# A change to a kernel

A Trainium2 kernel in raw Bass. Each change is traced through the code before it is run; then its result is given, and at the end why.

## The inputs

From the reference program:

~~~python
D_MODEL = 1024
BATCH = 1
SEQ = 512
DEPTH = 1
DEC_BATCH = 8
DEC_SEQ = 4
PAST_LEN = 4096
PAGE_SIZE = 128
HEAD_DIM = 64
Q_BLOCK = 128
NSA_HEADS = 8
NSA_KV_GROUPS = 2
NSA_HPG = NSA_HEADS // NSA_KV_GROUPS
CMP_LEN = 32
CMP_STRIDE = 16
CMP_HIDDEN = 2 * HEAD_DIM
SLC_LEN = 64
SLC_TOPN = 16
SLC_Q_BLOCK = 64
NSA_WIN = 512
FORCE_BONUS = 1.0e4
RWKV_HEADS = 8
RWKV_W = RWKV_HEADS * HEAD_DIM
R_DECAY = 64
R_ICLR = 64
R_GATE = 128
SHIFT_W = 3 * RWKV_W + R_DECAY + R_ICLR + R_GATE
GN_EPS = 64e-5
DIL_CONFIGS = ((128, 1), (512, 4), (2048, 16))
DIL_HPG = 4
DIL_HEADS = DIL_HPG * len(DIL_CONFIGS)
DIL_W = DIL_HEADS * HEAD_DIM
FF_HIDDEN = -(-8 * D_MODEL // (3 * 256)) * 256
NSA_Q = NSA_HEADS * HEAD_DIM
NSA_KV = 2 * NSA_KV_GROUPS * HEAD_DIM
NSA_GATE = 3 * NSA_HEADS
IN_SPLITS = (NSA_Q, NSA_KV, NSA_KV, NSA_KV, NSA_GATE, SHIFT_W, DIL_W, DIL_W, DIL_W, 3 * D_MODEL)
IN_W = sum(IN_SPLITS)
DEEPNORM_ALPHA = (2 * DEPTH) ** 0.25
DEEPNORM_BETA = (8 * DEPTH) ** -0.25
~~~

The reference program's inputs, by name, type and shape:

~~~text
x_prompt: float32 [1, 512, 1024]
x_sample: float32 [8, 4, 1024]
cache_nsa_cmp: float32 [1, 320, 2, 2, 128, 64]
cache_nsa_slc: float32 [1, 320, 2, 2, 128, 64]
cache_nsa_win: float32 [1, 8, 2, 2, 512, 64]
state_rwkv: float32 [1, 8, 8, 64, 64]
state_rwkv_shift: float32 [1, 8, 1, 1792]
cache_dil0: float32 [1, 8, 2, 4, 128, 64]
cache_dil1: float32 [1, 8, 2, 4, 512, 64]
cache_dil2: float32 [1, 8, 2, 4, 2048, 64]
page_table: int32 [8, 32]
c_prompt: float32 [1, 1024]
c_sample: float32 [8, 1024]
w_ada: float32 [1, 1024, 6144]
b_ada: float32 [1, 6144]
w_in: float32 [1, 1024, 8472]
phi_w1: float32 [1, 2, 32, 64, 128]
phi_pe: float32 [1, 2, 32, 64]
phi_w2: float32 [1, 2, 128, 64]
rw_mu: float32 [1, 1792]
rw_w0: float32 [1, 512]
rw_w2: float32 [1, 64, 512]
rw_a0: float32 [1, 512]
rw_a2: float32 [1, 64, 512]
rw_g2: float32 [1, 128, 512]
rw_kk: float32 [1, 512]
rw_ka: float32 [1, 512]
rw_rk: float32 [1, 8, 64]
rw_gn_g: float32 [1, 512]
rw_gn_b: float32 [1, 512]
w_br_a: float32 [1, 512, 1024]
w_br_b: float32 [1, 512, 1024]
w_br_c: float32 [1, 256, 1024]
w_o: float32 [1, 1024, 1024]
ln1_g: float32 [1, 1024]
ln1_b: float32 [1, 1024]
ln2_g: float32 [1, 1024]
ln2_b: float32 [1, 1024]
w_ffn1: float32 [1, 1024, 5632]
w_ffn2: float32 [1, 2816, 1024]
~~~

## The kernel

This version passes the check below. Parts that the changes do not touch are left out, as marked.

~~~python
import math
from contextlib import ExitStack
import numpy as np
import concourse.bass as bass
from concourse import mybir
P = 128
D = 1024
KD = D // P
SEQ = 512
DB, DT = 8, 4
NS = DB * DT
NT = SEQ + NS
HN = NT // 2
HD = 64
# ... lines 15 to 20 left out
FF = 2816
# ... lines 22 to 26 left out
NC_P = (SEQ - 32) // 16 + 1
NC_S = (PAST + DT - 32) // 16 + 1
# ... lines 29 to 66 left out
        self.eng, self.sem, self.n = eng, sem, 0
# ... lines 68 to 88 left out
        sem, sb, ps = (f(nc, ctx, "ada") for f in (sem_maker, sb_maker, ps_maker))
# ... lines 90 to 98 left out
        loaded = sem("loaded")
# ... lines 100 to 126 left out
            def _(act):
                act.wait_ge(loaded, NLOAD)
                nc.scalar.activation(c9[:, :], c9[:, :], ACT.Silu).then_inc(silu, 1)
# ... lines 130 to 187 left out
def split_high(eng, hi, x):
    return eng.tensor_copy(hi, x)
def split_low(eng, lo, x, hi):
    return eng.tensor_tensor(lo, x, hi.bitcast(F32), ALU.subtract)
# ... lines 192 to 197 left out
def in_projection(nc, a, m):
# ... lines 199 to 201 left out
    with ExitStack() as ctx:
        sem, sb, ps = (f(nc, ctx, "inp") for f in (sem_maker, sb_maker, ps_maker))
# ... lines 204 to 209 left out
        hsplit, wsplit, ch, done, evac, stored = sem("hsplit"), sem("wsplit"), sem("ch"), sem("done"), sem("evac"), [sem(f"st{i}") for i in range(4)]
        last = {g: n for n, (g, *_) in enumerate(tiles)}
        w_r = a["w_in"][0].rearrange("(k p) n -> p k n", p=P)
        with nc.Block() as block:
            @block.sync
            def _(sp):
                for g, (c, n, _) in enumerate(groups):
                    if g >= NW:
                        sp.wait_ge(wsplit, last[g - NW] + 1)
                    sp.dma_start(w[:, g % NW, :, 0:n], w_r[:, :, c:c + n]).then_inc(wl[g % NW], 16)
            @block.tensor
            def _(pe):
                for n, (g, j, t, rows) in enumerate(tiles):
                    pe.wait_ge(wsplit, n + 1)
                    if n >= 4:
                        pe.wait_ge(evac, n - 3)
                    for k in range(KD):
                        if n == 0:
                            pe.wait_ge(hsplit, k + 1)
                        i = split_product(pe, acc[0:rows, n % 4], (wh[:, n % 3, k, 0:rows], wl_[:, n % 3, k, 0:rows]),
                                          (hh[:, k], hl[:, k]), k == 0, k == KD - 1)
                    i.then_inc(done, 1)
            @block.vector
            def _(dve):
                c = Chain(dve, ch)
                for k in range(KD):
                    c(split_high(dve, hh[:, k], m["hT"][:, k]))
                    split_low(dve, hl[:, k], m["hT"][:, k], hh[:, k]).then_inc(hsplit, 1)
                for n, (g, j, t, rows) in enumerate(tiles):
                    if j == 0:
                        dve.wait_ge(wl[g % NW], 16 * (g // NW + 1))
                    if n >= 3:
                        dve.wait_ge(done, n - 2)
                    x = w[:, g % NW, :, j * P:j * P + rows]
                    c(split_high(dve, wh[:, n % 3, :, 0:rows], x))
                    split_low(dve, wl_[:, n % 3, :, 0:rows], x, wh[:, n % 3, :, 0:rows]).then_inc(wsplit, 1)
            @block.scalar
            def _(act):
                for n, (g, j, t, rows) in enumerate(tiles):
                    act.wait_ge(done, n + 1)
                    if n >= 4:
                        act.wait_ge(stored[n % 4], 16 * (n // 4))
                    nc.scalar.activation(halves(o[0:rows, n % 4, :]), acc[0:rows, n % 4, :, 0:HN], ACT.Copy).then_inc(evac, 1)
                    act.wait_ge(evac, n + 1)
                    act.dma_start(a["PT"][t * P:t * P + rows, :], o[0:rows, n % 4, :]).then_inc(stored[n % 4], 16)
                for s in range(4):
                    act.wait_ge(stored[s], 16 * len(range(s, len(tiles), 4)))
def token_major(nc, a, m):
    fgroups = [(i, min(4, len(TM_TILES) - i)) for i in range(0, len(TM_TILES), 4)]
    work = [(t, i, n) for t in range(5) for i, n in fgroups]
    with ExitStack() as ctx:
        sem, sb, ps = (f(nc, ctx, "tok") for f in (sem_maker, sb_maker, ps_maker))
# ... lines 262 to 269 left out
        loaded, turned, kept, pturned, pkept, sig = (
            sem(s) for s in ("loaded", "turned", "kept", "pturned", "pkept", "sig"))
        out = m["shift_rows_out"]
        rows = lambda t: P if t < 4 else NS
        with nc.Block() as block:
            @block.sync
            def _(sp):
                for i, t in enumerate(TM_TILES):
                    sp.dma_start(ft[:, i, :], a["PT"][t * P:(t + 1) * P, :]).then_inc(loaded, 16)
                t = TILE0["pb"] * P
                sp.dma_start(pt[:, :, :], a["PT"][t:t + SHIFT_W, SEQ - 1:NT].rearrange("(n p) t -> p n t", p=P)).then_inc(loaded, 16)
                t = TILE0["ga"] * P
                sp.dma_start(gt[:, :], a["PT"][t:t + 24, :]).then_inc(loaded, 16)
# ... lines 283 to 301 left out
            def _(dve):
                dve.wait_ge(pturned, 1)
                dve.tensor_copy(gate[:, 0:4, :], pp[:, 0, 0:P].rearrange("p (t c) -> p t c", t=4)[:, :, 0:24])
                dve.tensor_copy(gate[0:NS, 4, :], pp[0:NS, 0, P:P + 24]).then_inc(pkept, 1)
                for g in range(4):
                    n = min(512, SHIFT_W - g * 512)
                    dve.wait_ge(pturned, g + 2)
                    dve.tensor_copy(pbs[:, g * 512:g * 512 + n], pp[0:NS + 1, (g + 1) % 4, 0:n]).then_inc(pkept, 1)
                for w, (t, i0, n) in enumerate(work):
                    dve.wait_ge(turned, w + 1)
                    dve.tensor_copy(tok[0:rows(t), t, i0 * P:(i0 + n) * P], tp[0:rows(t), w % 4, 0:n * P]).then_inc(kept, 1)
            @block.scalar
            def _(act):
# ... lines 315 to 327 left out
                for t in range(5):
                    act.dma_start(a["TM"][t * P:t * P + rows(t), :], tok[0:rows(t), t, :]).then_inc(out, 16)
                n_out += 5
                act.wait_ge(out, 16 * n_out)
def new_cache_rows(sp, a, out):
    n = 0
    TM = a["TM"]
# ... lines 335 to 338 left out
    for g, (win, _) in enumerate(DIL):
# ... lines 340 to 344 left out
    for b in range(DB):
        rows = TM[SEQ + b * DT:SEQ + (b + 1) * DT]
        for name, col in (("cmp", 0), ("slc", 256), ("win", 512)):
            o = a[f"o_{name}_s"][0, b]
            w = o.shape[2]
            sp.dma_start(o.rearrange("v g t d -> t (v g) d")[w - DT:w],
                         rows[:, col:col + 256].rearrange("t (c d) -> t c d", d=HD)).then_inc(out, 16)
            n += 1
        for g, (win, _) in enumerate(DIL):
            for v in range(2):
                col = TM_COL["kc" if v == 0 else "vc"] + g * 256
                sp.dma_start(a[f"o_dil{g}_s"][0, b, v].rearrange("h t d -> t h d")[win - DT:win],
                             rows[:, col:col + 256].rearrange("t (c d) -> t c d", d=HD)).then_inc(out, 16)
# ... lines 358 to 360 left out
def shift_caches(sp, a, copied):
    n = 0
    for name, w, heads, cut in (("win", 512, 4, 4), ("dil0", 128, 8, 1), ("dil1", 512, 8, 4), ("dil2", 2048, 8, 28)):
        src = a["cache_nsa_win" if name == "win" else f"cache_{name}"][0].rearrange("b v h t d -> (b v h) (t d)")
        dst = a[f"o_{name}_s"][0].rearrange("b v h t d -> (b v h) (t d)")
        src, dst = src[:, DT * HD:], dst[:, 0:(w - DT) * HD]
        sp.dma_start(dst.rearrange("r (c n) -> r c n", c=cut), src.rearrange("r (c n) -> r c n", c=cut)).then_inc(copied, 16)
# ... lines 368 to 380 left out
        sem, sb, ps = (f(nc, ctx, "rw") for f in (sem_maker, sb_maker, ps_maker))
# ... lines 382 to 392 left out
def rwkv_elementwise(nc, a, m, pb, xm, cum, masks, gam, kk, kp, bb, r, k, v, gate, bonus):
    prm = m["prm"]
    with ExitStack() as ctx:
        sem, sb, ps = (f(nc, ctx, "rwe") for f in (sem_maker, sb_maker, ps_maker))
# ... lines 397 to 406 left out
        loaded, sht, ch, ach, z_in, z, zout, sqr, kkn, kkn2, bin_, bsum, exps, dqt, dqc, stored, cums, cumd, vdone, xmd = (sem(s) for s in (
            "loaded", "sht", "ch", "ach", "z_in", "z", "zout", "sqr", "kkn", "kkn2", "bin", "bsum", "exps", "dqt", "dqc", "stored", "cums", "cumd", "vdone", "xmd"))
        with nc.Block() as block:
            @block.sync
            def _(sp):
                t = TILE0["pb"] * P
                sp.dma_start(pb[:, :, :], a["PT"][t:t + SHIFT_W, :].rearrange("(n p) t -> p n t", p=P)).then_inc(loaded, 16)
                sp.dma_start(shs[:, :], a["state_rwkv_shift"][0].rearrange("b o w -> (b o) w")).then_inc(loaded, 16)
                sp.dma_start(w2[0:64, :], a["rw_w2"][0]).then_inc(loaded, 16)
                sp.dma_start(w2[64:128, :], a["rw_a2"][0]).then_inc(loaded, 16)
                sp.dma_start(g2[:, :], a["rw_g2"][0]).then_inc(loaded, 16)
                sp.dma_start(masks[:, :, :], a["c_masks"].rearrange("l p q -> p l q")).then_inc(loaded, 16)
                sp.wait_ge(dqc, 6)
                sp.dma_start(a["DQ"], dq[:, :, :]).then_inc(stored, 16)
                sp.wait_ge(stored, 16)
# ... lines 422 to 452 left out
            def _(act):
# ... lines 454 to 456 left out
                for n in range(12):
                    which, t = n // 4, n % 4
                    act.wait_ge(z, n + 1)
                    src = acc[:, n % 4, :, 0:HN]
# ... lines 461 to 528 left out
class SampleRecurrence:
    HR = HD // 2
    HH = HR // 2
    def __init__(self, nc, a, m, pb, xm, sem, sb):
        self.a, self.out = a, m["sample_state_out"]
        flat = lambda x: x.rearrange("p n t -> p (n t)")
        self.S = flat(m["oaT"][:, :, :])[:, 0:self.HR * HD].rearrange("p (i j) -> p i j", j=HD)
# ... lines 536 to 543 left out
        self.loaded, self.ch, self.done, self.back = (sem(s) for s in ("sloaded", "sch", "sdone", "sback"))
        self.n_loads = 0
    def load(self, sp):
        st, HR = self.a["state_rwkv"][0].rearrange("b h i j -> (b h) i j"), self.HR
        for ih in range(2):
            sp.dma_start(self.S[ih * 64:ih * 64 + 64], st[:, ih * HR:(ih + 1) * HR, :]).then_inc(self.loaded, 16)
            for b in range(DB):
                p0 = ih * 64 + b * 8
                rows = self.a["DQ"][b * DT:(b + 1) * DT]
                for t in range(DT):
                    sp.dma_start(self.q[t][p0:p0 + 8], rows[t, 0:5].rearrange("q (h d) -> h q d", h=8)).then_inc(self.loaded, 16)
                sp.dma_start(self.vs[p0:p0 + 8], rows[:, 5, :].rearrange("t (h d) -> h t d", h=8)[:, :, ih * HR:(ih + 1) * HR]).then_inc(self.loaded, 16)
        self.n_loads = 2 + 2 * DB * (DT + 1)
    def step(self, pool, c, t):
# ... lines 558 to 576 left out
        if t == DT - 1:
            pool.sem_inc(self.done, 1)
# ... lines 579 to 595 left out
def rwkv_chunks(nc, a, m, pb, xm, kk, kp, bb, r, k, v, cum, masks, gam):
    NL = 6
    STRICT, INCL, LOW0 = 6, 7, 8
    with ExitStack() as ctx:
        sem, sb, ps = (f(nc, ctx, "rwc") for f in (sem_maker, sb_maker, ps_maker))
# ... lines 601 to 610 left out
        S = sb("S", [P, 4, HD])
# ... lines 612 to 621 left out
        ch, turned, tkept, prod, pkept, lvx, xk, lvy, lvk, masked, x1, x1k, u, uk, od, ok, sd, sk, fin, fink, s0, akd, akk, osp, oadd = (
            sem(s) for s in ("ch", "turned", "tkept", "prod", "pkept", "lvx", "xk", "lvy", "lvk", "masked", "x1", "x1k",
# ... lines 624 to 626 left out
        at = lambda h: (slice((h % 2) * 64, (h % 2) * 64 + 64), h // 2)
# ... lines 628 to 630 left out
        with nc.Block() as block:
            @block.sync
            def _(sp):
                sample.load(sp)
                new_cache_rows(sp, a, m["token_rows_out"])
                shift_caches(sp, a, m["copied"])
                sample.store(sp)
            @block.tensor
            def _(pe):
                for n, src in enumerate((bb, kp, v)):
                    for t in range(4):
                        w = n * 4 + t
                        if w >= 4:
                            pe.wait_ge(tkept, w - 3)
# ... lines 645 to 648 left out
                pe.wait_ge(tkept, 12)
# ... lines 650 to 728 left out
            def _(pool):
                c = Chain(pool, sample.ch)
                pool.memset(S[:, :, :], 0.0).then_inc(s0, 1)
                for t in range(DT):
                    sample.step(pool, c, t)
            @block.vector
            def _(dve):
                c_ = Chain(dve, ch)
                for n, dst in enumerate((bt, kt, vt)):
                    for t in range(4):
                        w = n * 4 + t
                        dve.wait_ge(turned, w + 1)
                        dve.tensor_copy(dst[:, t, :], pp[:, w % 4 // 2, w % 2]).then_inc(tkept, 1)
                mask = lambda n: masks[:, n:n + 1, :].to_broadcast([P, 8, P])
                eye = m["ident"][:, :].unsqueeze(1).to_broadcast([P, 8, P])
                for t in range(5):
# ... lines 745 to 778 left out
                    for c in (2 * s, 2 * s + 1):
                        cb = slice((c % 2) * 64, (c % 2) * 64 + 64)
# ... lines 781 to 799 left out
            def _(act):
                for c in range(NCH):
                    act.wait_ge(osp, c + 1)
                    nc.scalar.activation(m["obT"][:, :, c * CH:(c + 1) * CH], pOs.rearrange("p (f c) -> p f c", f=4), ACT.Copy).then_inc(ok, 1)
                act.wait_ge(fink, 1)
                act.dma_start(a["o_rwkv_p"][0, 0].rearrange("h i j -> i h j"), so[:, :, :]).then_inc(out, 16)
                act.wait_ge(out, 16)
def rwkv_norm(nc, a, m, gate, bonus):
    o, prm = m["obT"], m["prm"]
    with ExitStack() as ctx:
        sem, sb, ps = (f(nc, ctx, "rwn") for f in (sem_maker, sb_maker, ps_maker))
# ... lines 811 to 813 left out
        ch, mean, cen, var, std = (sem(s) for s in ("ch", "mean", "cen", "var", "std"))
        with nc.Block() as block:
            @block.tensor
            def _(pe):
                for t in range(4):
                    head_sums(pe, acc[:, t], m["headones"][:, :], o[:, t]).then_inc(mean, 1)
                for t in range(4):
                    pe.wait_ge(cen, t + 1)
                    head_sums(pe, acc[:, t], m["headones"][:, :], sq[:, t]).then_inc(var, 1)
            @block.scalar
            def _(act):
                for t in range(4):
                    act.wait_ge(var, t + 1)
                    nc.scalar.activation(halves(sq[:, t]), acc[:, t, :, 0:HN], ACT.Sqrt, bias=eps[:, :], scale=1.0 / HD).then_inc(std, 1)
            @block.vector
            def _(dve):
                c = Chain(dve, ch)
# ... lines 831 to 843 left out
def debug(nc, a, m, name, n):
    if "dbg" in a:
        sem = nc.alloc_semaphore("dbgs" + name)
        with nc.Block() as block:
            @block.sync
            def _(sp):
                dbg = bass.AP(tensor=a["dbg"].tensor, offset=0, ap=[[n, P], [1, n]])
                v = m[name][:, :, :] if len(m[name].shape) == 3 else m[name][:, :, :, :].rearrange("p a b c -> p (a b) c")
                sp.dma_start(dbg, v.rearrange("p a b -> p (a b)")[:, 0:n]).then_inc(sem, 16)
                sp.wait_ge(sem, 16)
def compress(nc, a, m):
# ... lines 855 to 857 left out
    rows = lambda s: P if s < DB else SEQ // 16
    nwin = lambda s: NC_S if s < DB else NC_P
    tmark, n = [], 0
    for s, c in work:
        tmark.append(n)
# ... lines 863 to 881 stand in the diff
        with nc.Block() as block:
            @block.sync
# ... lines 884 to 895 stand in the diff
                pool.wait_ge(idx, 5)
                src = a["cache_nsa_cmp"][0].rearrange("n v g (c l) d -> (n v g c) (l d)", l=16)
# ... lines 898 to 907 stand in the diff
            def _(pe):
                pe.wait_ge(loaded, 80)
                pe.transpose(pK[:, 0, 0:32], per[:, :], m["ident"][0:32, 0:32]).then_inc(pet, 1)
                pe.wait_ge(pek, 1)
                for v in range(2):
                    for c in range(16):
                        i = pe.matmul(pH[:, 0, v:v + 1], w1[:, v, c, :], peT[:, v * 16 + c:v * 16 + c + 1], start=(c == 0), stop=(c == 15))
                i.then_inc(hcd, 1)
                pe.wait_ge(hck, 1)
                def turn(w):
# ... lines 918 to 923 left out
                    k = tmark[w]
                    for h in range(nhalf(s)):
                        for kq in range(2):
                            if k >= 4:
# ... lines 928 to 934 stand in the diff
                def hidden(w):
                    s, c = work[w]
# ... lines 937 to 946 stand in the diff
                    v, g = c // 2, c % 2
                    pe.wait_ge(act_, w + 1)
                    if w >= 2:
                        pe.wait_ge(ok, w - 1)
                    nw = nwin(s)
                    if v == 0:
                        i = pe.matmul(pK[g * HD:(g + 1) * HD, w % 2, 0:nw], w2[:, 0, :], hid[:, w % 2, 0:nw], start=True, stop=True)
                    else:
                        for h in range(nhalf(s)):
                            n = min(P, nw - h * P)
# ... lines 957 to 967 left out
            def _(act):
                act.wait_ge(hck, 1)
                for w, (s, c) in enumerate(work):
                    act.wait_ge(hd, w + 1)
                    if w >= 2:
                        act.wait_ge(od, w - 1)
                    nc.scalar.activation(hid[:, w % 2, 0:nwin(s)], pH[:, w % 2, 0:nwin(s)], ACT.Gelu_apprx_tanh,
                                         bias=hc[:, c // 2:c // 2 + 1]).then_inc(act_, 1)
            @block.vector
            def _(dve):
                ch = Chain(dve, ix)
                dve.wait_ge(loaded, 80)
                ch(dve.tensor_scalar(pt[:, :], pt[:, :], 32.0, None, ALU.mult))
                ch(dve.tensor_tensor(pt[:, :], pt[:, :], lane[:, 0:1].to_broadcast([P, 2 * DB]), ALU.add))
                for c in range(4):
                    dve.tensor_scalar(m["idx"][:, c, :], pt[:, :], float(8 * c), None, ALU.add).then_inc(idx, 1)
                dve.wait_ge(idx, 4)
# ... lines 985 to 992 stand in the diff
                        dve.wait_ge(hd, w - 1)
                    k = tmark[w]
# ... lines 995 to 1002 stand in the diff
                    v, g = c // 2, c % 2
                    dve.wait_ge(od, w + 1)
                    nw = nwin(s)
                    if v == 0:
                        gp = slice(g * HD, (g + 1) * HD)
                        dve.tensor_copy(m["kcT"][gp, s, 0:nw], pK[gp, w % 2, 0:nw]).then_inc(ok, 1)
                    else:
                        for h in range(nhalf(s)):
                            n = min(P, nw - h * P)
# ... lines 1012 to 1020 left out
def layer_norm_t(nc, a, m, tag, xin, out_tokens=None, gain="ln1"):
    prm = m["prm"]
    with ExitStack() as ctx:
        sem, sb, ps = (f(nc, ctx, tag) for f in (sem_maker, sb_maker, ps_maker))
# ... lines 1025 to 1030 left out
        pT = ps("pT", [P, 2, 512])
        ch, o1, summed, cen, var, std, ready, turned, kept = (sem(s) for s in (
            "ch", "o1", "summed", "cen", "var", "std", "ready", "turned", "kept"))
        stored = [m["y_out0"], m["y_out1"]]
        work = [(t, h) for t in range(5) for h in range(2)] if out_tokens else []
        rows = lambda t: P if t < 4 else NS
        with nc.Block() as block:
            @block.tensor
            def _(pe):
# ... lines 1040 to 1049 left out
                for w, (t, h) in enumerate(work):
# ... lines 1051 to 1054 left out
                    for j in range(4):
                        i = pe.transpose(pT[0:rows(t), w % 2, j * P:(j + 1) * P], xin[:, 4 * h + j, t * P:t * P + rows(t)], m["ident"][:, :])
                    i.then_inc(turned, 1)
            @block.scalar
            def _(act):
                act.wait_ge(var, KD)
                nc.scalar.activation(halves(sq[:, 0]), acc[:, 1, :, 0:HN], ACT.Sqrt, bias=eps[:, :], scale=1.0 / D).then_inc(std, 1)
                if work:
                    for w, (t, h) in enumerate(work):
                        act.wait_ge(kept, w + 1)
                        if t < 4:
                            dst = a[out_tokens[0]][0, t * P:(t + 1) * P, h * 512:(h + 1) * 512]
                        else:
                            dst = a[out_tokens[1]].rearrange("b t d -> (b t) d")[:, h * 512:(h + 1) * 512]
                        act.dma_start(dst, y[0:rows(t), w % 2, :]).then_inc(stored[w % 2], 16)
                    for s in range(2):
                        act.wait_ge(stored[s], 16 * (len(work) // 2))
            @block.vector
            def _(dve):
                c = Chain(dve, ch)
# ... lines 1075 to 1089 left out
                for w, (t, h) in enumerate(work):
# ... lines 1091 to 1093 left out
                    dve.tensor_copy(y[0:rows(t), w % 2, :], pT[0:rows(t), w % 2, :]).then_inc(kept, 1)
# ... lines 1095 to 1102 left out
def merge(nc, a, m):
    BR = (("w_br_a", "oaT", 4), ("w_br_b", "obT", 4), ("w_br_c", "ocT", 2))
    with ExitStack() as ctx:
        sem, sb, ps = (f(nc, ctx, "mrg") for f in (sem_maker, sb_maker, ps_maker))
# ... lines 1107 to 1113 left out
        loaded, wol, sig, done, used, ch, out, oused = (sem(s) for s in ("loaded", "wol", "sig", "done", "used", "ch", "out", "oused"))
        gl = [sem(f"g{i}") for i in range(2)]
        with nc.Block() as block:
            @block.sync
            def _(sp):
                at = 0
                for name, _, n in BR:
                    sp.dma_start(wb[:, at:at + n, :], a[name][0].rearrange("(k p) n -> p k n", p=P)).then_inc(loaded, 16)
# ... lines 1122 to 1131 left out
            def _(act):
                for n in range(KD):
                    act.wait_ge(gl[n % 2], 48 * (n // 2 + 1))
                    nc.scalar.activation(gt[:, 3 * (n % 2):3 * (n % 2) + 3, :], gt[:, 3 * (n % 2):3 * (n % 2) + 3, :], ACT.Sigmoid).then_inc(sig, 1)
            @block.tensor
            def _(pe):
                pe.wait_ge(loaded, 48)
                for n in range(KD):
                    at = 0
# ... lines 1141 to 1161 left out
            def _(dve):
                c = Chain(dve, ch)
                for n in range(KD):
# ... lines 1165 to 1170 left out
                    dve.sem_inc(used, 1)
                    dve.wait_ge(done, w + 2)
                    c(dve.tensor_tensor(halves(t2[:, :]), ac(w + 1), g(1), ALU.mult))
                    dve.sem_inc(used, 1)
# ... lines 1175 to 1179 left out
                for n in range(KD):
                    dve.wait_ge(out, n + 1)
                    gated_residual(dve, c, m["xT"], n, acc[:, n % 4, :, 0:HN], m["modT"], 2 * KD, t1[:, :])
                    dve.sem_inc(oused, 1)
    layer_norm_t(nc, a, m, "ln1", m["xT"])
def feed_forward(nc, a, m):
# ... lines 1186 to 1190 left out
    with ExitStack() as ctx:
        sem, sb, ps = (f(nc, ctx, "ffn") for f in (sem_maker, sb_maker, ps_maker))
# ... lines 1193 to 1199 left out
        loaded = [sem(f"w{i}") for i in range(3)]
        hsplit, wsplit, done, sd, used, used2, ch = (sem(s) for s in ("hsplit", "wsplit", "done", "sd", "used", "used2", "ch"))
        w1r = a["w_ffn1"][0].rearrange("(k p) n -> p k n", p=P)
        w2r = a["w_ffn2"][0].rearrange("(k p) n -> p k n", p=P)
        with nc.Block() as block:
            @block.sync
            def _(sp):
                for i, (t, u, k0, nk) in enumerate(PIECES):
                    if i >= 3:
                        sp.wait_ge(wsplit, i - 2)
                    src = w2r[:, k0:k0 + nk, t * P:(t + 1) * P] if u == 2 else w1r[:, :, u * FF + t * P:u * FF + (t + 1) * P]
                    sp.dma_start(w[:, i % 3, 0:nk, :], src).then_inc(loaded[i % 3], 16)
# ... lines 1212 to 1231 left out
            def _(act):
                for t in range(NF):
                    act.wait_ge(done, 2 * t + 1)
                    if t >= 2:
                        act.wait_ge(used, t - 1)
                    nc.scalar.activation(halves(sil[:, t % 2]), acc[:, 2 * t % 4, :, 0:HN], ACT.Silu).then_inc(sd, 1)
            @block.vector
            def _(dve):
                c = Chain(dve, ch)
                for k in range(KD):
# ... lines 1242 to 1250 left out
                    dve.sem_inc(hsplit, 1)
                def split(i):
# ... lines 1253 to 1257 left out
                    split_low(dve, wl[:, i % 3, 0:nk], w[:, i % 3, 0:nk], wh[:, i % 3, 0:nk]).then_inc(wsplit, 1)
                split(0)
                split(1)
                for t in range(NF):
# ... lines 1262 to 1269 left out
                    dve.sem_inc(used, 1)
                for n in range(-1, KD):
# ... lines 1272 to 1277 left out
                    dve.sem_inc(used2, 1)
    layer_norm_t(nc, a, m, "ln2", m["xT"], out_tokens=("o_y_p", "o_y_s"), gain="ln2")
def prompt_attention(nc, a, m):
# ... lines 1281 to 1284 left out
    with ExitStack() as ctx:
        sem, sb, ps = (f(nc, ctx, "pat") for f in (sem_maker, sb_maker, ps_maker))
# ... lines 1287 to 1295 left out
        pT = sb("pT", [P, 2, 3, SEQ])
# ... lines 1297 to 1301 left out
        loaded, qs, sc, sx, ex, wt, sd, tr, tk, pv, oe, ch = (
            sem(n) for n in ("loaded", "qs", "sc", "sx", "ex", "wt", "sd", "tr", "tk", "pv", "oe", "ch"))
# ... lines 1304 to 1320 left out
        with nc.Block() as block:
# ... lines 1322 to 1382 left out
            def _(act):
# ... lines 1384 to 1386 left out
                for i in range(NU + 2):
                    if i < NU:
# ... lines 1389 to 1396 left out
                        else:
                            act.wait_ge(ex, 4 * i + 3)
                            act.sem_inc(ex, 1)
                    if i >= 2:
# ... lines 1401 to 1403 left out
                        for b in range(3):
# ... lines 1405 to 1408 left out
                            nc.scalar.activation(pT[0:r, u % 2, b, 0:c], pX[0:r, b, 0:c], ACT.Copy).then_inc(tk, 1)
            @block.gpsimd
            def _(pool):
                for u in range(NU):
                    pool.wait_ge(wt, u + 1)
                    for b in range(3):
                        n = branch(u, b)[3]
                        pool.tensor_scalar(s[:, u % 3, b, 0:n], s[:, u % 3, b, 0:n], st[:, u % 4, 2, b:b + 1], None, ALU.mult).then_inc(sd, 1)
# ... lines 1417 to 1459 left out
        sb = sb_maker(nc, ctx, "sna")
# ... lines 1461 to 1469 left out
def sample_compressed(nc, a, m):
    QD, gd, osum, selb = m["QD"], m["gd"], m["osum"], m["selb"]
    with ExitStack() as ctx:
        sem, sb, ps = (f(nc, ctx, "sco") for f in (sem_maker, sb_maker, ps_maker))
# ... lines 1474 to 1481 left out
        pT = sb("pT", [P, 2, 2, P])
# ... lines 1483 to 1490 left out
        loaded, qz, qdd, sc, sx, ex, pn, tr, tk, im, ik, gs, od, ch = (sem(n) for n in (
            "loaded", "qz", "qdd", "sc", "sx", "ex", "pn", "tr", "tk", "im", "ik", "gs", "od", "ch"))
        with nc.Block() as block:
# ... lines 1494 to 1516 left out
            def _(pool):
                pool.memset(QD[:, :, :], 0.0).then_inc(qz, 1)
# ... lines 1519 to 1548 left out
            def _(act):
                for g in range(2):
                    act.wait_ge(sx, g + 1)
                    nc.scalar.activation(s[:, g, :], s[:, g, :], ACT.Exp, bias=st[:, g, 0:1], accum_out=st[:, g, 1:2]).then_inc(ex, 1)
            @block.vector
            def _(dve):
# ... lines 1555 to 1569 left out
                for g in range(2):
# ... lines 1571 to 1573 left out
                    dve.tensor_copy(pT[0:n, g, 1, :], pX[0:n, g, P:2 * P]).then_inc(tk, 1)
# ... lines 1575 to 1592 left out
def sample_window(nc, a, m):
    QD, gd, osum = m["QD"], m["gd"], m["osum"]
    W = 512
    with ExitStack() as ctx:
        sem, sb, ps = (f(nc, ctx, "swi") for f in (sem_maker, sb_maker, ps_maker))
# ... lines 1598 to 1601 left out
        KT = sb("KT", [P, 2, 512])
        s = sb("s", [P, 2, W + DT])
        bias = sb("bias", [P, W + DT])
        pT = sb("pT", [P, 2, 5, P])
# ... lines 1606 to 1611 left out
        loaded, kt, kk, sc, scn, sx, ex, tr, tk, od, ch, ok = (sem(n) for n in (
            "loaded", "kt", "kk", "sc", "scn", "sx", "ex", "tr", "tk", "od", "ch", "ok"))
        with nc.Block() as block:
            @block.sync
            def _(sp):
                for b in range(DB):
                    for v, buf in ((0, K), (1, V)):
                        for g in range(GRP):
                            sp.dma_start(buf[:, b, :, g * HD:(g + 1) * HD], a["cache_nsa_win"][0, b, v, g].rearrange("(p l) d -> p l d", l=4)).then_inc(loaded, 16)
                t = TILE0["kvw"] * P
                sp.dma_start(KN[:, :], a["PT"][t:t + P, SEQ:NT]).then_inc(loaded, 16)
                c = TM_COL["win"] + P
                sp.dma_start(VN[:, :, :], a["TM"][SEQ:NT, c:c + P].rearrange("(b q) c -> q b c", q=DT)).then_inc(loaded, 16)
                sp.dma_start(bias[:, :], a["c_wbias"]).then_inc(loaded, 16)
            NLOAD = 16 * (4 * DB + 3)
            @block.tensor
            def _(pe):
# ... lines 1629 to 1646 left out
                for g in range(2):
# ... lines 1648 to 1657 left out
                    for b in range(4):
                        o = pO[32 * b:32 * b + 32, 0:P]
                        rows = slice(32 * b, 32 * b + 32)
# ... lines 1661 to 1665 left out
            def _(act):
                for g in range(2):
                    act.wait_ge(sx, DB + g + 1)
                    nc.scalar.activation(s[:, g, :], s[:, g, :], ACT.Exp, bias=st[:, g, 0:1], accum_out=st[:, g, 1:2]).then_inc(ex, 1)
            @block.vector
            def _(dve):
# ... lines 1672 to 1690 left out
                for g in range(2):
                    dve.wait_ge(tr, g + 1)
                    dve.tensor_copy(pT[:, g, 0:4, :], pX[:, 0, :].rearrange("p (l r) -> p l r", l=4)).then_inc(tk, 1)
                    dve.tensor_copy(pT[0:DT, g, 4, :], pX[0:DT, 1, 0:P]).then_inc(tk, 1)
# ... lines 1695 to 1698 left out
                    dve.sem_inc(ok, 1)
def sample_selected(nc, a, m):
    QD, gd, osum, selb, idx = m["QD"], m["gd"], m["osum"], m["selb"], m["idx"]
    NKS = 2
    with ExitStack() as ctx:
        sem, sb, ps = (f(nc, ctx, "ssl") for f in (sem_maker, sb_maker, ps_maker))
# ... lines 1705 to 1709 left out
        KT = sb("KT", [P, 2, 512])
# ... lines 1711 to 1713 left out
        pT = KT
# ... lines 1715 to 1721 left out
        loaded, kt, kk, sc, sx, scn, snk, mx, ex, tr, tk, od, ok, ch, ft, kr = (sem(n) for n in (
# ... lines 1723 to 1726 left out
        with nc.Block() as block:
            @block.sync
            def _(sp):
                t = TILE0["kvs"] * P
                sp.dma_start(KN[:, :], a["PT"][t:t + P, SEQ:NT]).then_inc(loaded, 16)
                c = TM_COL["slc"] + P
                sp.dma_start(VN[:, :, :], a["TM"][SEQ:NT, c:c + P].rearrange("(b q) c -> q b c", q=DT)).then_inc(loaded, 16)
                sp.dma_start(rel, a["c_rel"].partition_broadcast(P)).then_inc(loaded, 16)
                sp.dma_start(nbias[:, :], a["c_nbias"]).then_inc(loaded, 16)
            @block.gpsimd
            def _(pool):
                src = a["cache_nsa_slc"][0].rearrange("n v g (c l) d -> (n v g c) (l d)", l=16)
# ... lines 1739 to 1754 left out
            def _(pe):
# ... lines 1756 to 1774 left out
                for g in range(2):
# ... lines 1776 to 1798 left out
                    def values(t):
                        k = 40 * g + 32 + t
                        pe.wait_ge(kk, k + 1)
                        for b in range(4):
                            for j in range(4):
                                n = 4 * t + j
                                h, l = n // 16, n % 16
                                i = pe.matmul(pO[32 * b:32 * b + 32, 0:P], pT[:, k % 2, j * P + 32 * b:j * P + 32 * b + 32],
# ... lines 1807 to 1822 left out
            def _(act):
                for g in range(2):
                    for u in range(8 * g, 8 * g + 8):
                        act.wait_ge(kg[u % NKS], 32 * (u // NKS + 1))
                        if u >= 2:
                            act.wait_ge(kt, 4 * (u - 1))
                        nc.scalar.activation(KR[:, u % 2].rearrange("p l (g d) -> p g l d", g=GRP),
                                             K[:, u % NKS].rearrange("p g (l d) -> p g l d", l=16), ACT.Copy).then_inc(kr, 1)
                    act.wait_ge(mx, g + 1)
                    nc.scalar.activation(s[:, :], s[:, :], ACT.Exp, bias=st[:, g, 0:1], accum_out=st[:, g, 1:2]).then_inc(ex, 1)
            @block.vector
            def _(dve):
                c = Chain(dve, ch)
# ... lines 1836 to 1839 left out
                def score(w):
                    b = w // 8
                    r = slice(32 * (b % 4), 32 * (b % 4) + 32)
# ... lines 1843 to 1847 left out
                for g in range(2):
                    for w in range(32 * g, 32 * g + 32):
                        dve.wait_ge(kt, w + 1)
                        k = w + 8 * g
                        def free():
                            if w - 32 * g >= 2:
                                dve.wait_ge(sc, w - 1)
                            elif g:
# ... lines 1856 to 1886 left out
                for f in range(2):
                    for g in range(GRP):
                        for n in range(HPG):
                            r = slice((n % 2) * HD, (n % 2) * HD + HD)
# ... lines 1891 to 1897 stand in the diff
    loads = [("w_in", c, t) for c, _, t in GROUPS if t >= TILE0["gm"]]
    loads += [("w_ada", t * P, t) for t in range(2 * KD, MODT, 4)]
    n_gate = sum(l[0] == "w_in" for l in loads)
    with ExitStack() as ctx:
        sem, sb, ps = (f(nc, ctx, "sdi") for f in (sem_maker, sb_maker, ps_maker))
        kv = [sb(f"kv{i}", [P, NK, HD]) for i in range(3)]
# ... lines 1904 to 1909 left out
        tot = sb("tot", [P, 2])
        o = sb("o", [P, 3, HD])
        oo = sb("oo", [P, HD])
        pq = ps("pq", [P, 2, 512])
# ... lines 1914 to 1920 stand in the diff
        acc = ps("acc", [P, 2, 2, 512])
        wl = [sem(f"w{i}") for i in range(NW)]
# ... lines 1923 to 1930 stand in the diff
            new = a["TM"][SEQ:NT, c:c + 256].rearrange("(b i) (h d) -> h b i d", i=DT, h=4)
            for h in range(4):
                if g > 0:
                    own = a["TM"][SEQ:NT, c + h * HD:c + (h + 1) * HD]
                    sp.dma_start(buf[NS * h:NS * (h + 1), NK - 1, :], own).then_inc(done, 16)
                for t in range(DT):
# ... lines 1937 to 1940 left out
                    else:
                        src = cache[:, v, h].rearrange("b (i r) d -> b r i d", r=dil)[:, t]
                        sp.dma_start(dst[:, 0:NK - 1, :], src).then_inc(done, 16)
        with nc.Block() as block:
            @block.sync
            def _(sp):
                t = TILE0["qc"] * P
                sp.dma_start(qf[:, :, :], a["PT"][t:t + 768, SEQ:NT].rearrange("(n p) t -> p n t", p=P)).then_inc(fl, 16)
                sp.dma_start(bias[:, :, :], a["c_dbias"]).then_inc(loaded, 16)
                rows(sp, 0, 0, kv[0], kvl[0])
                sp.wait_ge(qk, 2)
                sp.dma_start(a["QC"], qt[:, :]).then_inc(qst, 16)
                sp.wait_ge(qst, 16)
# ... lines 1954 to 1963 stand in the diff
                    src, col, _ = loads[l]
                    act.dma_start(w[:, l % NW, :, :], a[src][0].rearrange("(k p) n -> p k n", p=P)[:, :, col:col + 512]).then_inc(wl[l % NW], 16)
                def softmax(g):
                    act.wait_ge(sx, g + 1)
# ... lines 1968 to 1970 left out
                at = SOFTMAX_AFTER
                for l, (src, _, t0) in enumerate(loads):
                    for j in range(4):
                        if src == "w_in":
# ... lines 1975 to 1982 left out
                        if (l, j) in at:
                            softmax(at.index((l, j)))
                    if src == "w_ada":
# ... lines 1986 to 1995 left out
            def _(pe):
# ... lines 1997 to 2000 left out
                for l, (src, _, _) in enumerate(loads):
                    pe.wait_ge(wl[l % NW], 16 * (l // NW + 1))
                    for j in range(4):
                        if src == "w_in":
# ... lines 2005 to 2007 left out
                            for k in range(KD):
                                for h in range(2):
                                    i = pe.matmul(acc[:, n % 2, h, 0:HN], w[:, l % NW, k, j * P:(j + 1) * P],
                                                  m["hT"][:, k, h * HN:(h + 1) * HN], start=(k == 0), stop=(k == KD - 1))
                            i.then_inc(gdone, 1)
                        else:
# ... lines 2014 to 2016 left out
                            elif j == 0:
# ... lines 2018 to 2021 left out
                    if src == "w_ada":
# ... lines 2023 to 2026 left out
            def _(dve):
                c = Chain(dve, ch)
                dve.wait_ge(qtr, 1)
                dve.tensor_scalar(qt[:, 0:512], pq[0:NS, 0, :], HD ** -0.5, None, ALU.mult).then_inc(qk, 1)
                dve.tensor_scalar(qt[:, 512:768], pq[0:NS, 1, 0:256], HD ** -0.5, None, ALU.mult).then_inc(qk, 1)
# ... lines 2032 to 2045 stand in the diff
                    dve.sem_inc(kvused, 1)
                dve.tensor_reduce(tot[:, 0:1], st[:, 0, :], AX, ALU.min).then_inc(sx, 1)
                dve.wait_ge(ex, 4)
# ... lines 2049 to 2056 left out
                for h in range(4):
                    r = slice((h % 2) * HD, (h % 2) * HD + HD)
# ... lines 2059 to 2064 left out
def build(nc, a):
    with ExitStack() as ctx:
        def sb(name, shape, dt=F32):
            return ctx.enter_context(nc.sbuf_tensor(name, shape, dt))
# ... lines 2069 to 2076 left out
        with ExitStack() as mixer:
            for name, chunks in (("hT", KD), ("oaT", 4), ("obT", 4), ("ocT", 2)):
# ... lines 2079 to 2095 left out
        def _(sp):
            sp.wait_ge(m["copied"], 16 * 4)
# ... lines 2098 to 2101 left out
def constants():
# ... lines 2103 to 2133 left out
    c["dbias"] = np.stack([-np.array(slopes(12))[4 * g + h][:, None] * d * (128 - np.arange(129))
                           for g, (_, d) in enumerate(DIL)], 1).astype(np.float32)
    return c
_INS = ["x_prompt", "x_sample", "cache_nsa_cmp", "cache_nsa_slc", "cache_nsa_win", "state_rwkv",
        "state_rwkv_shift", "cache_dil0", "cache_dil1", "cache_dil2", "page_table", "c_prompt", "c_sample",
        "w_ada", "b_ada", "w_in", "phi_w1", "phi_pe", "phi_w2", "rw_mu", "rw_w0", "rw_w2", "rw_a0", "rw_a2",
# ... lines 2140 to 2170 left out
~~~

## The check

Each version is built for the chip and then run in the instruction-level simulator with its race detector on. The run must end, and the outputs must be finite and agree with the reference within bounds. A version can fail by a data race, a semaphore race, a deadlock, NaN or inf, wrong values, a read of memory that it has not written, or a refusal by the build. The simulator fills memory that was never written with NaN and refuses most reads of bytes that still belong to an earlier tile.

## Change 1, to the kernel above

~~~diff
--- before.py
+++ after.py
@@ -863,19 +863,23 @@
         n += 2 * nhalf(s)
     with ExitStack() as ctx:
         sem, sb, ps = (f(nc, ctx, "cmp") for f in (sem_maker, sb_maker, ps_maker))
-        w1 = sb("w1", [P, 2, 16, P])
+        w1h, w1l = sb("w1h", [P, 2, 16, P], F32R), sb("w1l", [P, 2, 16, P], F32R)
         w2 = sb("w2", [P, 2, HD])
         per = sb("per", [32, P])
         peT = sb("peT", [P, 32])
         hc = sb("hc", [P, 2])
-        R = sb("R", [P, 2, 2, 4, 1024])
-        RT = sb("RT", [P, 2, 8, 256])
+        R = [[sb("R0", [P, 4, 1024]), sb("R1", [P, 4, 1024])],
+             [sb("R2", [P, 4, 1024]), m["hT"][:, :, :].rearrange("p k t -> p (k t)")[:, 0:4096].rearrange("p (c n) -> p c n", c=4)]]
+        RTh, RTl = sb("RTh", [P, 2, 8, 257], F32R), sb("RTl", [P, 2, 8, 257], F32R)
+        zero = sb("zero", [P, 16])
+        w1 = R[1][0][:, :, :].rearrange("p c n -> p (c n)").rearrange("p (v c h) -> p v c h", v=2, c=16)
         hid = sb("hid", [P, 2, 256])
         pt = sb("pt", [P, 2 * DB], I32)
         lane = sb("lane", [P, 1], I32)
         pT = ps("pT", [P, 4, 512])
         pH = ps("pH", [P, 2, 512])
         pK = ps("pK", [P, 2, 512])
+        wfree = sem("wfree")
         loaded, idx, ix, pet, pek, hcd, hck, turned, tkept, hd, act_, od, ok = (
             sem(s) for s in ("loaded", "idx", "ix", "pet", "pek", "hcd", "hck", "turned", "tkept", "hd", "act", "od", "ok"))
         got, got_p = [sem(f"got{i}") for i in range(2)], sem("gotp")
@@ -884,12 +888,12 @@
             def _(sp):
                 sp.dma_start(pt[:, :], a["page_lanes"]).then_inc(loaded, 16)
                 sp.dma_start(lane[:, :], a["c_lane"]).then_inc(loaded, 16)
-                sp.dma_start(w1[:, :, :, :], a["phi_w1"][0].rearrange("v l d h -> v (l d) h").rearrange("v (c p) h -> p v c h", p=P)).then_inc(loaded, 16)
+                sp.dma_start(w1, a["phi_w1"][0].rearrange("v l d h -> v (l d) h").rearrange("v (c p) h -> p v c h", p=P)).then_inc(loaded, 16)
                 sp.dma_start(w2[:, :, :], a["phi_w2"][0].rearrange("v h d -> h v d")).then_inc(loaded, 16)
                 sp.dma_start(per[:, :], a["phi_pe"][0].rearrange("v l d -> (v l d)").rearrange("(c p) -> c p", p=P)).then_inc(loaded, 16)
                 sp.wait_ge(tkept, tmark[4 * (DB - 1)])
                 sp.wait_ge(m["token_rows_out"], 16 * NEW_ROW_STORES)
-                sp.dma_start(R[0:32, DB % 2, 0, :, :],
+                sp.dma_start(R[DB % 2][0][0:32, :, :],
                              a["o_cmp_p"][0, 0].rearrange("v g (c l) d -> c (v g) (l d)", l=16)).then_inc(got_p, 16)
             @block.gpsimd
             def _(pool):
@@ -898,10 +902,12 @@
                 for s in range(DB):
                     if s >= 2:
                         pool.wait_ge(tkept, tmark[4 * (s - 1)])
+                    elif s == 1:
+                        pool.wait_ge(wfree, 2)
                     for h in range(2):
                         for c in range(4):
                             pool.indirect_dma_start(
-                                out=R[:, s % 2, h, c, :], out_offset=None, in_=src,
+                                out=R[s % 2][h][:, c, :], out_offset=None, in_=src,
                                 in_offset=bass.IndirectOffsetOnAxis(ap=m["idx"][:, c, 2 * s + h:2 * s + h + 1], axis=0),
                             ).then_inc(got[s % 2], 16)
             @block.tensor
@@ -928,7 +934,7 @@
                                 pe.wait_ge(tkept, k - 3)
                             for j in range(4):
                                 kc = kq * 4 + j
-                                i = pe.transpose(pT[:, k % 4, j * P:j * P + rows(s)], R[0:rows(s), s % 2, h, c, kc * P:(kc + 1) * P],
+                                i = pe.transpose(pT[:, k % 4, j * P:j * P + rows(s)], R[s % 2][h][0:rows(s), c, kc * P:(kc + 1) * P],
                                                  m["ident"][0:rows(s), 0:rows(s)])
                             i.then_inc(turned, 1)
                             k += 1
@@ -937,10 +943,15 @@
                     pe.wait_ge(tkept, tmark[w] + 2 * nhalf(s))
                     if w >= 2:
                         pe.wait_ge(act_, w - 1)
-                    nw = nwin(s)
+                    nw = nwin(s) + 1
+                    if w == 0:
+                        pe.wait_ge(wfree, 3)
                     for q in range(16):
-                        i = pe.matmul(pH[:, w % 2, 0:nw], w1[:, c // 2, q, :], RT[:, w % 2, q % 8, q // 8:q // 8 + nw],
-                                      start=(q == 0), stop=(q == 15))
+                        lo, hi = w1l[:, c // 2, q, :], w1h[:, c // 2, q, :]
+                        x = slice(q // 8, q // 8 + nw)
+                        xh, xl = RTh[:, w % 2, q % 8, x], RTl[:, w % 2, q % 8, x]
+                        for n, (l, r) in enumerate(((hi, xh), (hi, xl), (lo, xh))):
+                            i = pe.matmul(pH[:, w % 2, 0:nw], l, r, start=(q == 0 and n == 0), stop=(q == 15 and n == 2))
                     i.then_inc(hd, 1)
                 def project(w):
                     s, c = work[w]
@@ -985,8 +996,16 @@
                 dve.sem_inc(idx, 1)
                 dve.wait_ge(pet, 1)
                 dve.tensor_copy(peT[:, :], pK[:, 0, 0:32]).then_inc(pek, 1)
+                ch(split_high(dve, w1h[:, :, :, :], w1))
+                split_low(dve, w1l[:, :, :, :], w1, w1h[:, :, :, :]).then_inc(wfree, 1)
+                ch(dve.memset(zero[:, :], 0.0))
+                for x in (RTh, RTl):
+                    ch(dve.tensor_copy(x[:, :, :, 256], zero[:, :].rearrange("p (s k) -> p s k", s=2)))
+                dve.sem_inc(wfree, 1)
                 dve.wait_ge(hcd, 1)
                 dve.tensor_copy(hc[:, :], pH[:, 0, 0:2]).then_inc(hck, 1)
+                dve.wait_ge(hck, 1)
+                dve.sem_inc(wfree, 1)
                 def keep(w):
                     s, c = work[w]
                     if w >= 2:
@@ -995,8 +1014,10 @@
                     for h in range(nhalf(s)):
                         for kq in range(2):
                             dve.wait_ge(turned, k + 1)
-                            dve.tensor_copy(RT[:, w % 2, kq * 4:kq * 4 + 4, h * P:h * P + rows(s)],
-                                            pT[:, k % 4, :].rearrange("p (j c) -> p j c", j=4)[:, :, 0:rows(s)]).then_inc(tkept, 1)
+                            at = (slice(None), w % 2, slice(kq * 4, kq * 4 + 4), slice(h * P, h * P + rows(s)))
+                            x = pT[:, k % 4, :].rearrange("p (j c) -> p j c", j=4)[:, :, 0:rows(s)]
+                            ch(split_high(dve, RTh[at], x))
+                            split_low(dve, RTl[at], x, RTh[at]).then_inc(tkept, 1)
                             k += 1
                 def result(w):
                     s, c = work[w]
@@ -1891,7 +1912,7 @@
                             src = pF[g * HD:(g + 1) * HD, f, 0:P].rearrange("p (b g q n) -> p g n b q", b=4, g=2, q=DT)[:, g, n]
                             dst = m["oaT"][r, 2 * g + n // 2, SEQ + 16 * f:SEQ + 16 * f + 16].rearrange("p (b q) -> p b q", q=DT)
                             dve.tensor_copy(dst, src)
-SOFTMAX_AFTER = [(1, 1), (3, 1), (5, 3)]
+SOFTMAX_AFTER = [(1, 3), (3, 3), (7, 3)]
 def sample_dilated(nc, a, m):
     NK = 129
     NW = 2
@@ -1914,7 +1935,7 @@
         pf = ps("pf", [P, 512])
         fl, qtr, qk, qst, loaded, sx, ex, ch, fin, ft = (sem(n) for n in (
             "fl", "qtr", "qk", "qst", "loaded", "sx", "ex", "ch", "fin", "ft"))
-        kvl = [sem(f"kvl{i}") for i in range(3)]
+        kvl = [sem(f"kvl{n}") for n in range(6)]
         kvused = sem("kvused")
         w = sb("w", [P, NW, KD, 512])
         go = sb("go", [P, 2, NT])
@@ -1923,8 +1944,6 @@
         gdone, gevac, mdone, mevac = (sem(n) for n in ("gdone", "gevac", "mdone", "mevac"))
         gst = [sem(f"gst{i}") for i in range(2)]
         NROW = [32, 20, 20]
-        def row_count(n):
-            return 16 * sum(NROW[i // 2] for i in range(n % 3, n + 1, 3))
         def rows(sp, g, v, buf, done):
             cache, (win, dil) = a[f"cache_dil{g}"][0], DIL[g]
             c = TM_COL["kc" if v == 0 else "vc"] + 256 * g
@@ -1954,10 +1973,16 @@
                 for h in range(4):
                     sp.dma_start(q[NS * h:NS * (h + 1), :, :],
                                  a["QC"].rearrange("q (g h d) -> q g h d", g=3, h=4)[:, :, h, :]).then_inc(loaded, 16)
-                for n in range(1, 6):
+                for n in (2, 4):
                     if n >= 3:
                         sp.wait_ge(kvused, n - 2)
-                    rows(sp, n // 2, n % 2, kv[n % 3], kvl[n % 3])
+                    rows(sp, n // 2, 0, kv[n % 3], kvl[n])
+            @block.gpsimd
+            def _(pool):
+                for n in (1, 3, 5):
+                    if n >= 3:
+                        pool.wait_ge(kvused, n - 2)
+                    rows(pool, n // 2, 1, kv[n % 3], kvl[n])
             @block.scalar
             def _(act):
                 def load(l):
@@ -2032,14 +2057,14 @@
                 dve.wait_ge(loaded, 16 * 5)
                 for g in range(3):
                     K, V = kv[2 * g % 3], kv[(2 * g + 1) % 3]
-                    dve.wait_ge(kvl[2 * g % 3], row_count(2 * g))
+                    dve.wait_ge(kvl[2 * g], 16 * NROW[g])
                     c(dve.tensor_tensor(K[:, :, :], K[:, :, :], q[:, g, :].unsqueeze(1).to_broadcast([P, NK, HD]), ALU.mult))
                     c(dve.tensor_reduce(s[:, g, :], K[:, :, :], AX, ALU.add))
                     dve.sem_inc(kvused, 1)
                     c(dve.tensor_tensor(s[:, g, :], s[:, g, :], bias[:, g, :], ALU.add))
                     dve.tensor_reduce(st[:, 0, g:g + 1], s[:, g, :], AX, ALU.max, negate=True).then_inc(sx, 1)
                     dve.wait_ge(ex, g + 1)
-                    dve.wait_ge(kvl[(2 * g + 1) % 3], row_count(2 * g + 1))
+                    dve.wait_ge(kvl[2 * g + 1], 16 * NROW[g])
                     t3 = V[:, :, :].rearrange("p n d -> p d n")
                     c(dve.tensor_tensor(t3, t3, s[:, g, :].unsqueeze(1).to_broadcast([P, HD, NK]), ALU.mult))
                     c(dve.tensor_reduce(o[:, g, :], t3, AX, ALU.add))
~~~

### Trace

1. Hunks in order.
- compress, allocation: w1 becomes F32R pair w1h/w1l. R becomes R0, R1, R2 plus a view of m["hT"]. RT becomes F32R pair RTh/RTl of width 257. New: zero, wfree, and w1 as a view of R[1][0] (R2).
- sync: the w1 load targets that view; the prompt load targets R[0][0].
- gpsimd: new `elif s == 1: pool.wait_ge(wfree, 2)`; outputs go to R[s % 2][h].
- tensor: the transpose source is renamed; hidden() uses nw + 1 columns, three F32R products per q, and waits for wfree 3 at w == 0.
- vector: splits w1, zeroes column 256 and raises wfree three times; keep() writes two halves.
- sample_dilated: SOFTMAX_AFTER moves, kvl grows to six semaphores, V rows move to gpsimd, and DVE waits change.

2. Shapes of the new views. One half of R is 4*1024 = 4096 fp32 per partition. The w1 view is 2*16*128 = 4096, which fits R2 exactly. hT holds 8*544 = 4352, and [0:4096] gives c=4, n=1024. The zero tile is 16 = 2*8, matching x[:, :, :, 256] of [P, 2, 8]. All agree.

3. Window columns. NC_S = (4100-32)//16+1 = 255, so nw = 256. For q = 0..7 columns 0..255 are read, for q = 8..15 columns 1..256. keep() writes 0..255 (two halves of 128) and the pad writes 256, so every byte is written. NC_P = 31, so nw = 32 and q >= 8 reads columns 1..32. Prompt rows fill 0..31, and column 32 holds finite data from work w-2 in the same slot. It reaches only output column 31, while ACT reads 0:31. No NaN comes from there. The output is 256 fp32 = 1 KiB inside one bank.

4. Operand legality. split_low in keep() takes x from PSUM and hi from SBUF, so one PSUM tensor input only, as the Trainium skill's PSUM page requires. Both PE operands are F32R and written by DVE as F32R. start is set at q == 0, n == 0 only, and stop at q == 15, n == 2: one group of 48 products. The hi*hi, hi*lo and lo*hi terms are the same form as in_projection's split.

5. Same-engine read after write in keep(). `ch(split_high(...))` waits on completion through ix before split_low reads RTh[at]. The PSUM slot is released by split_low's tkept, which is the last reader of x. One tkept per piece remains, so the tmark counts hold. The slot reuse wait `hd, w - 1` covers both RTh and RTl. Closed by those lines.

6. Who touches R2 at the start? Writer: the sync DMA into w1, counted in loaded 80. Readers: first DVE, `ch(split_high(dve, w1h..., w1))` and split_low; second PE, `i = pe.matmul(pH[:, 0, v:v + 1], w1[:, v, c, :], peT...)`, 32 of them, v = 0, 1 and c = 0..15. The PE matmuls are unchanged text, but the name w1 now means R2. Next writer: gpsimd at s = 1, h = 0, c = 0..3, with `out=R[1][0][:, c, :]`. Both readers must precede it.

7. Values of wfree. Increment 1: split_low of w1. Increment 2: `dve.sem_inc(wfree, 1)` after the two pad copies. Only then comes `dve.wait_ge(hcd, 1)`, then the hc copy, `dve.wait_ge(hck, 1)`, and increment 3. So wfree == 3 follows hcd, which is raised by the last of the PE's 32 matmuls; wfree == 2 does not follow hcd.

8. What does gpsimd know at s = 1? It waited idx 5 and then wfree 2. idx is raised by DVE before pek. The s = 0 gathers wait nothing from PE, and the tkept wait applies only for s >= 2. Is there a hidden path from PE through DVE? Before increment 2 DVE waited on loaded, on idx and ix (its own), and on pet. pet is the transpose ahead of the PE's hc matmuls, and they start only after pek. The chain semaphore ix is DVE's own. No path from the 32 matmuls to increment 2 exists.

9. Following it: DVE raises pek, PE starts its v = 0 matmuls on R2 while DVE splits R2; DVE finishes splits and pads and raises wfree to 2; the pool issues the gather into R2 for c = 0, covering columns 0..1023, i.e. w1[:, 0, 0:8, :]. Nothing holds PE's reads of those bytes ahead of it. On a usual schedule the matmuls are short and finish first, so values may be right, but the order is absent and a race detector sees a DMA write against PE reads. If the gather did win, hc would be wrong too.

10. Could increment 3 make wfree 2 early in another way? The pad copies are chained after split_low on the in-order DVE, so 2 means increments 1 and 2. No ambiguity there. PE's wait for 3 before hidden(0) correctly covers w1h, w1l and the pads.

11. hT as R[1][1]. Its contents are destroyed at s = 1. sample_dilated reads `m["hT"][:, k, h * HN:(h + 1) * HN]` for the gates. Which of the two functions runs first is in lines left out. If compress ran first, the gates would be wrong. This stays open, and would show later than a race in compress.

12. Prompt load. It waits for tkept tmark[28], meaning samples up to s = 6 have been turned out of slot 0; R[0][0] is then free. The got_p reader is renamed consistently: s % 2 = 0, h = 0. Closed.

13. sample_dilated loads. Slots: n = 1 → 1, 2 → 2, 3 → 0, 4 → 1, 5 → 2. n = 3 waits kvused 1 (K of g 0 freed slot 0); n = 4 waits 2 (V of g 0 freed slot 1); n = 5 waits 3 (K of g 1 freed slot 2). DVE waits 16*NROW[g] on kvl[2g] and kvl[2g+1], each with a single batch of NROW[g] DMAs: for g > 0, 4*(1+4) = 20. Two queues no longer share a semaphore. Sound, with the g = 0 count of 32 resting partly on omitted lines.

14. SOFTMAX_AFTER. gm gives 3072/512 = 6 w_in loads, so (7, 3) lies in the w_ada part, where the `if (l, j) in at` test still runs. ACT waits sx, which DVE raises from the kv loads alone as far as printed. No cycle shows.

15. Weighing. The fault met first is in compress: the gather of sample 1 into R2 is unordered with the PE's bias matmuls reading w1, because the wait is for 2 and the increment that follows hcd is the third. It is missing on every schedule, whatever the timing. The hT question ranks behind it and depends on unseen lines. The forecast is a data race.

Verdict before the run: it fails with a data race (chance of passing: 7 in 100).

### Result

The version failed with a data race.

~~~text
RaceCondition: Single-core race (core 0)
WRITE(cmp_R2) without proper synchronization with prior op READ(cmp_R2) which is PE instruction #4269, but this WRITE is only synchronized with PE instructions through #4268. The current op is SDMA packets on SWDGE queue 0 (qPoolDynamic) engines 0,1,2,3,4,5,6,7,8,9,10,11,12,13,14,15 (#80 on engine 0).
Prior Instruction I-7273 :  PE Matmult wait:S[cmp_pek]>=1 out=[dt.float32@cmp_pH_set:[[1024, 128], [1, 1]]] in=[dt.float32@cmp_peT_set:[[32, 128], [1, 1]], dt.float32@cmp_R2_set:[[4096, 128], [1, 128]]] start_tensor_calc=True stop_tensor_calc=False tile_size=(128, 128) tile_position=(0, 0) 
Current Instruction I-7096 :  PL DMACopy out=[dt.float32@cmp_R2_set:[[4096, 128], [1, 1024]]] in=[dt.float32@in_cache_nsa_cmp_dram_set:[[1024, 10240], [1, 1024]], dt.int32@idx_set+2:[[64, 128], [1, 1]], R[Pool_last_index_7094]] queue=qPoolDynamic mode=Copy oob_is_err=True cce_op=AluOpType.bypass single_packet=False ant_dge_precooked=False  update:S[cmp_got1]+=16
~~~

## Trying a fix

Steps 7 to 9 found it: cmp_R2's PE read #4269 waits cmp_pek>=1, and the gather updating cmp_got1 is ordered only through #4268. The repair must put hcd before that gather; wfree's third increment supplies this and keeps the buffer sharing.

~~~diff
--- before.py
+++ after.py
@@ -904,5 +904,5 @@
                         pool.wait_ge(tkept, tmark[4 * (s - 1)])
                     elif s == 1:
-                        pool.wait_ge(wfree, 2)
+                        pool.wait_ge(wfree, 3)
                     for h in range(2):
                         for c in range(4):
~~~

Count 3 follows hcd, raised by the last bias matmul, and includes split_low's read of R2, so both readers precede the sample 1 gathers. Neither hcd nor hck needs those gathers, so no cycle arises. No space or count changes. The remaining risk is a second fault: hT overwritten before sample_dilated reads it, if compress runs first, or an error in the new pool queue loads. Passing is more likely than not. Chance of passing: 83 in 100.

The patched version passed the check.

The pass confirms that waiting for 3 closes the race and brings no deadlock; the patched version was not run on a chip. The patch cures the fault and keeps the whole change. It gives up the overlap of sample 1's gathers, those into the `hT` view included, with the bias matmuls and the `hc` copy. No other printed place needs mending: PE already waits for 3. The pool queue loads were not tested alone.

## Why change 1 failed

The deciding rule is in the message: a write needs synchronization with the earlier read. The Trainium skill's page "Trainium Architecture — The Big Picture" calls unsynced concurrent access to the same memory a real hazard, so results on a chip could be harmed: a gather that lands early corrupts the bias sums. How often it would was not measured. In the kernel before the change `w1` had its own buffer, which no gather wrote.

The trace in hindsight. The forecast was right. Step 8 decided it: no path leads from the 32 matmuls to increment 2.

Step 14 is false in "raises from the kv loads alone": `dve.wait_ge(ex, g + 1)` stands before the next group's `sx`, so the second and third `sx` also need an earlier softmax. Step 13's "Two queues no longer share a semaphore" is false: before the change only sync issued these loads. Step 3 is false in "from work w-2" for the last two prompt works: work w-2 is then a prompt work too and wrote only columns 0..31, so column 32 still holds data of the last sample. That data is finite, so the step's conclusion stands.

Step 14's six loads and steps 11 and 13 lean on left-out lines. Step 9's "On a usual schedule the matmuls are short and finish first" is a guess about timing. The patched version keeps the hT view and passed, so the doubt of step 11 did not show as a failure in the simulator.

To carry over. When a buffer becomes a view of a slot that a later DMA fills, list every reader of the old name on every engine, and check that the waits ahead of the DMA, taken together, follow every one of them, not merely the reads of the engine that raises the semaphore.
